# A change to a kernel

A Trainium2 kernel in raw Bass. Each change is traced through the code before it is run; then its result is given, and at the end why.

## The inputs

From the reference program:

~~~python
D_MODEL = 2048
BATCH = 1
SEQ = 512
DEPTH = 1
DEC_BATCH = 8
DEC_SEQ = 1
PAST_LEN = 4096
PAGE_SIZE = 128
D_MIX = D_MODEL
LRU_WIDTH = D_MIX // 2
LRU_HEADS = 8
LRU_BLOCK = LRU_WIDTH // LRU_HEADS
LRU_C = 8.0
CONV_W = 4
GDN_HEADS = 8
GDN_DK = 128
GDN_DV = (D_MIX - LRU_WIDTH) // GDN_HEADS
GDN_QK_WIDTH = GDN_HEADS * GDN_DK
GDN_V_WIDTH = GDN_HEADS * GDN_DV
GDN_CONV_DIM = 2 * GDN_QK_WIDTH + GDN_V_WIDTH
GDN_CHUNK = 64
IN_COLS = 2 * LRU_WIDTH + GDN_CONV_DIM + GDN_V_WIDTH + 2 * GDN_HEADS
N_MEM = 256
XA_HEADS = 4
XA_HEAD_DIM = D_MODEL // XA_HEADS
XA_WIDTH = XA_HEADS * XA_HEAD_DIM
D_FF = -(-8 * D_MODEL // (3 * 256)) * 256
EPS = 1e-6
kernel_name = 'hymba_rglru_gdn_memxattn_decoder_step'
F32 = jnp.float32
~~~

The reference program's inputs, by name, type and shape:

~~~text
x_prompt: float32 [1, 512, 2048]
x_sample: float32 [8, 1, 2048]
mem_prompt: float32 [1, 256, 2048]
state_lru_conv: float32 [1, 8, 3, 1024]
state_lru_h: float32 [1, 8, 1024]
state_gdn_conv: float32 [1, 8, 3, 3072]
state_gdn_S: float32 [1, 8, 8, 128, 128]
cache_mem_k: float32 [1, 8, 256, 4, 512]
cache_mem_v: float32 [1, 8, 256, 4, 512]
norm_mix_pre: float32 [1, 2048]
norm_mix_post: float32 [1, 2048]
w_in: float32 [1, 2048, 6160]
lru_conv_w: float32 [1, 4, 1024]
lru_conv_b: float32 [1, 1024]
lru_gate_x_w: float32 [1, 8, 128, 128]
lru_gate_x_b: float32 [1, 1024]
lru_gate_a_w: float32 [1, 8, 128, 128]
lru_gate_a_b: float32 [1, 1024]
lru_lambda: float32 [1, 1024]
gdn_conv_w: float32 [1, 4, 3072]
gdn_A_log: float32 [1, 8]
gdn_dt_bias: float32 [1, 8]
gdn_norm_w: float32 [1, 128]
w_out: float32 [1, 2048, 2048]
norm_xa_pre: float32 [1, 2048]
norm_xa_post: float32 [1, 2048]
norm_mem: float32 [1, 2048]
xa_wq: float32 [1, 2048, 2048]
xa_wk: float32 [1, 2048, 2048]
xa_wv: float32 [1, 2048, 2048]
xa_wo: float32 [1, 2048, 2048]
norm_ffn_pre: float32 [1, 2048]
norm_ffn_post: float32 [1, 2048]
ffn_w_gate: float32 [1, 2048, 5632]
ffn_w_up: float32 [1, 2048, 5632]
ffn_w_down: float32 [1, 5632, 2048]
~~~

## The kernel

This version passes the check below. Parts that the changes do not touch are left out, as marked.

~~~python
from contextlib import ExitStack
import itertools
import concourse.bass as bass
from concourse import mybir
from concourse.alu_op_type import AluOpType as ALU
ACT = mybir.ActivationFunctionType
AX_X = mybir.AxisListType.X
F32 = mybir.dt.float32
F32R = mybir.dt.float32r
P = 128
EPS = 1e-6
KS = 4
COLS = 256
RAW = 4
SPLIT = 2
class Gemm:
    def __init__(self, name, sources, iters, blocks, slabs, chunks, high, low, memory=False, tokens=None):
        self.tokens = tokens
        self.name, self.sources, self.iters, self.blocks, self.slabs = name, sources, iters, blocks, slabs
        self.chunks, self.high, self.low, self.memory = chunks, high, low, memory
# ... lines 21 to 33 left out
def loop(engine, first, end, body):
    if end - first == 1:
        body(first)
    elif end > first:
        with engine.Fori(first, end) as i:
            body(i)
def build(nc, i, o):
    D = i["w_out"].shape[2]
    SEQ = i["x_prompt"].shape[1]
    B = i["x_sample"].shape[0]
    T = SEQ + B
    HALF = T // 2
    NC = D // P
    W = i["lru_lambda"].shape[1]
    LC = W // P
    H = i["gdn_A_log"].shape[1]
    QKV = i["gdn_conv_w"].shape[2]
    GC = QKV // P
# ... lines 52 to 54 left out
    TT = SEQ // P
# ... lines 56 to 70 left out
    with ExitStack() as ctx:
# ... lines 72 to 94 left out
        def after(name, count):
            return sem(name), IN_SEQUENCE[name][1] + count
# ... lines 97 to 101 left out
        ident = sb("ident", [P, P])
        ones = sb("ones", [P, P])
# ... lines 104 to 108 left out
        CH = NC * T * 4
# ... lines 110 to 115 left out
        XH, XL, H0, H1, M0, W0 = (arena0 + k * CH for k in range(6))
# ... lines 117 to 119 left out
        W0 = M1 + CH
        SLAB = KS * COLS * 4
# ... lines 122 to 148 left out
        qkv = at("qkv", [P, GC * T], F32, H0)
# ... lines 150 to 152 left out
        lru_a = at("lru_a", [P, LC, T], F32, XH + CC * P * 4)
        lru_w = at("lru_w", [P, 2, LC, P], F32, XH + CC * P * 4)
        gate_a = at("gate_a", [P, LC, T], F32, XL)
        gate_x = at("gate_x", [P, LC, T], F32, XL + HT)
        HG = H // 2
        GT = HG * P * 4
        top = [XH]
        def more(name, shape, dt=F32):
            t = at(name, shape, dt, top[0])
            size = 4
            for n in shape[1:]:
# ... lines 164 to 181 stand in the diff
        lower = more("lower", [P, P])
# ... lines 183 to 190 stand in the diff
        head_row = more("head_row", [P, 2 * H, P])
        assert top[0] <= XH + CC * P * 4
        top[0] = CONV
        bg_rows = more("bg_rows", [P, T])
        bg = more("bg", [P, TT + 1, 40])
        SPW = LC + (TT + 1) * H
        sp = [more(f"softplus{k}", [P, SPW]) for k in range(6)]
        row_par = more("row_par", [P, 2, H])
        beta = more("beta", [P, (TT + 1) * H])
        gate = more("gate", [P, (TT + 1) * H])
        gc = more("gc", [P, TT * H])
        egc = more("egc", [P, TT * H])
        begc = more("begc", [P, TT * H])
        dgc = more("dgc", [P, TT * H])
        glast = more("glast", [P, TT * H])
        o_ms = more("o_ms", [P, TT * H])
# ... lines 207 to 212 left out
        top[0] = XH
# ... lines 214 to 227 left out
        top[0] = CONV
# ... lines 229 to 283 left out
        XH_ = i["cache_mem_k"].shape[3]
        DC = D // XH_ // P
        SCALE = float(D // XH_) ** -0.5
# ... lines 287 to 289 left out
        top[0] = H0
# ... lines 291 to 296 left out
        top[0] = CONV
# ... lines 298 to 308 left out
        ps = ctx.enter_context(nc.psum_tensor("ps", [P, 8, 512], F32))
# ... lines 310 to 316 left out
        def wide(w):
            def sources(it, j, s):
                return [(slice(0, 2 * COLS), cols(w, it, j, 2, 0, s * (KS // 2), KS // 2, 2 * COLS))]
            return sources
# ... lines 321 to 325 left out
        SL = NC // KS
# ... lines 327 to 333 left out
        DB = D // COLS
# ... lines 335 to 352 left out
        PARTS = [(0, 8), (8, 20), (28, 16)]
        assert sum(n for _, n in PARTS) == FF and 28 == HS and all(n % KS == 0 for _, n in PARTS)
        UNITS = []
        n = UP
        for p, (c0, cn) in enumerate(PARTS):
# ... lines 358 to 385 left out
        assert [c for n in range(UP, END) for c in SPLITS[n]] == list(range(FF))
# ... lines 387 to 396 left out
        for t, (rows, n, _) in enumerate(row_tiles):
            per = 4 if n == P else NC
            for c in range(0, NC, per):
# ... lines 400 to 403 left out
                turns.append((t, c, per, n, to))
# ... lines 405 to 409 left out
        ROOT_AT = 3 * TT + 1
        SCALE_AT = {ROOT_AT + 1 + 3 * n: MT + n for n in range(TT + 1)}
        assert max(SCALE_AT) < g_wk.iters * g_wk.blocks * g_wk.slabs
# ... lines 413 to 434 stand in the diff
            return next((c for c in range(NC) if p0 + 4 * c // 3 == p), None)
        O_BANK = g_out[0].acc(1) * 4
        def gemm_convolved(engine, split, g, after_block, first, second):
            def body(it, start=False, end=False):
                for j in range(g.blocks):
                    for s in range(SPLIT + (not (start and j == 0)), g.slabs + SPLIT):
                        if s == g.slabs + SPLIT - 1:
# ... lines 442 to 452 left out
        def _(pool):
            pool.memset(ones[:], 1.0).then_inc(sem("consts"), 1)
            pool.memset(ident[:], 0.0).then_inc(sem("consts"), 1)
# ... lines 456 to 459 left out
            for src, dst in (("state_lru_conv", "s_lru_conv"), ("state_gdn_conv", "s_gdn_conv")):
                pool.dma_start(o[dst][0, :, 0:TAPS - 2, :], i[src][0, :, 1:TAPS - 1, :]).then_inc(sem("stored"), 16)
# ... lines 462 to 474 left out
            for c0, cn, p_out, s_out in ((0, W, "p_lru_conv", "s_lru_conv"), (W, QKV, "p_gdn_conv", "s_gdn_conv")):
                pool.dma_start(o[p_out][0, 0], e[0:TAPS - 1, c0:c0 + cn]).then_inc(sem("stored"), 16)
                pool.dma_start(o[s_out][0, :, TAPS - 2, :], e[TAPS - 1:EDGE, c0:c0 + cn]).then_inc(sem("stored"), 16)
            pool.wait_ge(*after("gates", LC))
            pool.tensor_tensor(gate_x[:], gate_x[:], lx[:].rearrange("p (c t) -> p c t", t=T), ALU.mult).then_inc(sem("gated_x"), 1)
            pool.wait_ge(*after("lru_scanned", 1))
            pool.wait_ge(sem("stored"), 16 * 6)
            pool.memset(upper[:], 1.0).then_inc(sem("masks0"), 1)
            pool.memset(lower[:], 1.0).then_inc(sem("masks0"), 1)
            pool.memset(blocks_mask[:], 0.0).then_inc(sem("masks0"), 1)
            pool.memset(pair_mask[:], 0.0).then_inc(sem("masks0"), 1)
# ... lines 486 to 489 left out
            pool.memset(pair_mask[:, 1:P:2], 0.0).then_inc(sem("masks"), 1)
# ... lines 491 to 494 left out
            for l in range(LEVELS):
                r = 1 << l
                odd = blocks_mask[:, l].rearrange("p (q o r) -> p q o r", o=2, r=r)[:, :, 1, :]
# ... lines 498 to 504 left out
                                   pattern=[[2 * r, n], [0, r]], channel_multiplier=-1).then_inc(sem("masks"), 1)
            pool.tensor_tensor(gy[:], gy[:], lx[:], ALU.mult).then_inc(sem("lru_out"), 1)
# ... lines 507 to 541 stand in the diff
            pool.wait_ge(*after("h_rows", 2))
            pool.dma_start(o["p_lru_h"][0], h_rows[0:1, :]).then_inc(sem("stored"), 16)
# ... lines 544 to 547 left out
            def sum_squares(g, c0, tile):
                def block(it, first=False, end=False):
                    for j in range(g.blocks - end):
                        b = g.block(it, j)
                        v = tile[:].rearrange("p c t -> p (c t)")[:, bass.ds((it * g.blocks + j) * 2 * T, 2 * T)]
# ... lines 553 to 616 left out
            pool.wait_ge(sem("stored"), 16 * (6 + 2 + 2))
        @block_.sync
        def _(sp):
# ... lines 620 to 647 left out
            sp.wait_ge(sem("turned"), NC // 4)
# ... lines 649 to 675 left out
            def load_down(n):
                p, v, n0, _ = [u for u in UNITS if u[2] <= n][-1]
# ... lines 678 to 721 left out
        def _(act):
            def row_squares(tiles):
                for t in tiles:
                    rows, n, _ = row_tiles[t]
# ... lines 726 to 745 left out
                    act.wait_ge(sem("turned"), k + 1)
# ... lines 747 to 751 left out
            def gemm(g, evacuate, peel=0, final=None):
                last = g.name in (last_gemm.name, g_bg.name)
                taken, rest = evacuate if type(evacuate) is tuple else (None, evacuate)
# ... lines 755 to 803 left out
            def take_convolved(g, func, out, c0):
                def pad(m):
                    def evacuate(it, j):
                        b = acc_ready(g, it, j)
                        chunk = it * (2 * g.blocks) + (2 * j + m)
# ... lines 809 to 824 left out
                def activate(m):
                    def evacuate(it, j):
                        chunk = it * (2 * g.blocks) + (2 * j + m)
# ... lines 828 to 837 left out
            def take(g, func, out):
                def evacuate(it, j):
                    b = acc_ready(g, it, j)
                    for m in range(2):
                        chunk = it * (2 * g.blocks) + (2 * j + m)
# ... lines 843 to 857 left out
            act.activation(beta[:].rearrange("p (n h) -> p n h", h=H), bg[:, :, 0:H], ACT.Sigmoid).then_inc(sem("beta"), 1)
# ... lines 859 to 865 left out
            act.wait_ge(sem("stored"), 16 * 6)
            for c in range(2 * H):
                if c >= 2:
                    act.wait_ge(*after("l2_summed", c - 1))
                act.activation(l2_sq[:, c % 2], qkv[:, c * T:(c + 1) * T], ACT.Square).then_inc(sem("l2_squares"), 1)
# ... lines 871 to 876 left out
            act.activation(gate_a[:], gate_a[:], ACT.Tanh, scale=-0.5).then_inc(sem("lru_tanh"), 1)
# ... lines 878 to 881 left out
            act.activation(s_bg[:, 1], ps[:, 0, BH:2 * BH], ACT.Exp).then_inc(sem("s_bg_wide"), 1)
            act.wait_ge(*after("s_bg_wide", 1))
            act.wait_ge(sem("s_S_loaded"), 16 * B)
            for m in range(BH):
                ins = act.activation(s_S[:, m], s_S[:, m], ACT.Copy, scale=s_bg[:, 1, m:m + 1])
# ... lines 887 to 889 left out
            act.activation(s_t[:], s_t[:], ACT.Sqrt).then_inc(sem("s_root"), 1)
            act.wait_ge(*after("gc_ready", 1))
# ... lines 892 to 921 stand in the diff
            act.activation(o_root[:], o_ms[:], ACT.Sqrt).then_inc(sem("o_root"), 1)
            act.wait_ge(*after("lru_out", 1))
            halves = [(gy, 0), (gy, 1), (z, 0), (z, 1)]
            for g in range(2):
                act.wait_ge(*step("S_done", g, TT - 1))
            for k, (src, part) in enumerate(halves):
                if k >= 2:
                    act.wait_ge(*after("o_done", (k - 1) * H // 2))
                act.activation(x_high[:, 4 * k:4 * k + 4], src[:, part * 4 * T:(part + 1) * 4 * T].rearrange("p (c t) -> p c t", t=T),
                               ACT.Copy).then_inc(sem("mixed_high"), 1)
# ... lines 932 to 940 left out
            def take_branch(g, j):
# ... lines 942 to 946 left out
                act.activation(branch[g][:, 2 * j:2 * j + 2], acc, ACT.Copy).then_inc(sem("acc_taken"), 1)
# ... lines 948 to 998 left out
            def exponentials(h, t):
# ... lines 1000 to 1003 left out
                act.activation(probs[:, t], ps[:, h % 2 * 2 + t // 2, t % 2 * M:(t % 2 + 1) * M], ACT.Exp, bias=stats[:, 0, n:n + 1],
                               scale=SCALE, accum_out=stats[:, 1, n:n + 1]).then_inc(sem("exponentials"), 1)
# ... lines 1006 to 1023 left out
            act.activation(s_probs[0:B * XH_], ps[0:B * XH_, 0, 0:M], ACT.Exp, bias=s_stats[0:B * XH_, 1:2], scale=SCALE,
                           accum_out=s_stats[0:B * XH_, 2:3]).then_inc(sem("s_exp"), 1)
# ... lines 1026 to 1166 left out
        def _(dve):
# ... lines 1168 to 1210 left out
            def gemm(g, evacuate, peel=0):
                last = g.name in (last_gemm.name, g_bg.name)
                taken, rest = evacuate if type(evacuate) is tuple else (None, evacuate)
# ... lines 1214 to 1229 left out
            def convolve(g, c0, w0, wn, bias):
                def half(m):
                    def evacuate(it, j):
                        chunk = it * (2 * g.blocks) + (2 * j + m)
# ... lines 1234 to 1284 left out
            heads = x[:, LC:SPW].rearrange("p (n h) -> p n h", h=H)
# ... lines 1286 to 1313 left out
            dve.wait_ge(sem("stored"), 16 * 6)
# ... lines 1315 to 1333 left out
            def samples_start():
                for k, dst in enumerate((s_q, s_k, s_v)):
                    src = qkv[:].rearrange("p (c t) -> p t c", t=T)[:, SEQ:T, k * H:(k + 1) * H]
# ... lines 1337 to 1384 left out
            dve.wait_ge(sem("stored"), 16 * 6)
# ... lines 1386 to 1388 left out
            for c in range(2 * H):
# ... lines 1390 to 1392 left out
                dve.scalar_tensor_tensor(v, v, P ** -0.5 if c < H else 1.0, ps[:, b:b + 2, 0:HALF], ALU.mult, ALU.mult).then_inc(sem("normed"), 1)
            dve.wait_ge(*after("normed", 2 * H))
            dve.wait_ge(*after("beta", 1))
# ... lines 1396 to 1402 left out
            dve.tensor_tensor(dgc[:], ps[:, 4, TT * H:2 * TT * H], gc[:], ALU.subtract).then_inc(sem("gc_ready"), 1)
            dve.wait_ge(*after("gc_exps", 3))
            dve.wait_ge(*after("beta", 1))
            dve.tensor_tensor(begc[:], beta[:, 0:TT * H], egc[:], ALU.mult).then_inc(sem("gdn_small"), 1)
            for g in range(2):
                ins = dve.memset(S[g][:], 0.0)
# ... lines 1409 to 1413 left out
            dve.wait_ge(*after("S_clear", 1))
            dve.wait_ge(sem("masks"), 3 + LEVELS)
            def wide(t, n, g):
# ... lines 1417 to 1469 stand in the diff
                dve.wait_ge(*after("mixed_high", k + 1))
                if k == 1:
                    dve.wait_ge(sem("stored"), 16 * (6 + 2 + 2))
                dve.tensor_tensor(x_low[:, 4 * k:4 * k + 4], src[:, part * 4 * T:(part + 1) * 4 * T].rearrange("p (c t) -> p c t", t=T),
                                  x_high[:, 4 * k:4 * k + 4].bitcast(F32), ALU.subtract).then_inc(sem("mixed_low"), 1)
            for s in range(SPLIT):
                split_low(g_out[0], 0, s)
            for g in range(2):
                dve.wait_ge(*step("o_taken", g, TT - 1))
            dve.tensor_scalar(o_ms[:], o_ms[:], 1.0 / P, EPS, ALU.mult, ALU.add).then_inc(sem("o_ms"), 1)
# ... lines 1480 to 1758 left out
            def scale(u):
# ... lines 1760 to 1834 left out
        def _(pe):
# ... lines 1836 to 1844 left out
                    ins.then_inc(sem("turned"), 1)
# ... lines 1846 to 1938 left out
            pe.matmul(ps[:, 1, 0:BH], ones[:], s_t[:], start=True, stop=True).then_inc(sem("s_qk_ready"), 1)
# ... lines 1940 to 1946 left out
            pe.transpose(ps[0:BH, 6, P:2 * P], s_k[:], ident[:]).then_inc(sem("s_rows_ready"), 1)
            pe.wait_ge(*after("s_o_squares", 1))
            pe.matmul(ps[:, 5, 0:BH], ones[:], s_t[:], start=True, stop=True).then_inc(sem("s_o_summed"), 1)
# ... lines 1950 to 1957 left out
            pe.wait_ge(sem("masks"), 3 + LEVELS)
            pe.matmul(ps[:, 4, 0:TT * H], upper[:], gate[:, 0:TT * H], start=True, stop=True)
            pe.matmul(ps[:, 4, TT * H:2 * TT * H], ones[:], gate[:, 0:TT * H], start=True, stop=True).then_inc(sem("gc_summed"), 1)
            hx = lx[:].rearrange("p (c t) -> p c t", t=T)
            for k in range(2):
                for q in range(4):
                    ins = pe.transpose(ps[0:B + 1, 6 + k, q * P:(q + 1) * P], hx[:, 4 * k + q, SEQ - 1:T], ident[:])
                ins.then_inc(sem("h_turned"), 1)
            pe.wait_ge(*after("gdn_small", 1))
# ... lines 1967 to 2062 stand in the diff
            for h in range(H):
                pe.wait_ge(*after("o_normed", h + 1))
                if h >= 4:
                    pe.wait_ge(*after("o_done", h - 3))
                for n in range(TT):
                    c = (2 * H + h) * T + n * P
                    ins = pe.transpose(ps[:, O_BANK + h % 4, n * P:(n + 1) * P], qkv[:, c:c + P], ident[:])
                ins.then_inc(sem("o_turned"), 1)
            def group_summed(acc, bank, g, name):
# ... lines 2072 to 2083 left out
            def slab(g, p, ready=None):
                c0 = p % SL * KS
# ... lines 2086 to 2125 left out
            pe.wait_ge(sem("k_rows"), 16)
# ... lines 2127 to 2147 left out
            pe.wait_ge(sem("v_rows"), 16)
# ... lines 2149 to 2194 left out
            bank = g_o.acc(DB - 2) * 4
# ... lines 2196 to 2203 left out
            def products(n0, tiles, n, first=False):
                for s, k in enumerate(tiles):
# ... lines 2206 to 2210 left out
                    for j, (bank, (w, x)) in itertools.product(range(2 if first else 1), enumerate(PRODUCTS)):
# ... lines 2212 to 2220 left out
                        for half in ((j,) if first else range(2)):
                            kp = 2 * s + half
                            high, low = weight(w_hi[k], w, half), weight(w_lo[k], w, half)
# ... lines 2224 to 2234 left out
            def down_unit(p, w, n0, b, fresh=False):
                c0, cn = PARTS[p]
# ... lines 2237 to 2279 left out
def kernel(**inputs):
# ... lines 2281 to 2286 left out
    lc, lh, gc = (inputs[n].shape for n in ("state_lru_conv", "state_lru_h", "state_gdn_conv"))
# ... lines 2288 to 2296 left out
    ins = {n: nc.dram_tensor(f"in_{n}", a.shape, mb.dt.from_np(a.dtype), kind="ExternalInput").ap()
           for n, a in ((n, arrays[f"in_{n}"]) for n in inputs)}
# ... lines 2299 to 2302 left out
~~~

## The check

Each version is built for the chip and then run in the instruction-level simulator with its race detector on. The run must end, and the outputs must be finite and agree with the reference within bounds. A version can fail by a data race, a semaphore race, a deadlock, NaN or inf, wrong values, a read of memory that it has not written, or a refusal by the build. The simulator fills memory that was never written with NaN and refuses most reads of bytes that still belong to an earlier tile.

## Change 1, to the kernel above

~~~diff
--- before.py
+++ after.py
@@ -164,18 +164,12 @@
                 size *= n
             top[0] += (size + 31) // 32 * 32
             return t
-        half_t = [more(f"half_t{g}", [P, HG, P]) for g in range(2)]
-        vb = [more(f"vb{g}", [P, HG, P]) for g in range(2)]
-        kdec = [more(f"kdec{g}", [P, HG, P]) for g in range(2)]
-        kbg = [more(f"kbg{g}", [P, HG, P]) for g in range(2)]
-        grow = [more(f"grow{g}", [P, HG, P]) for g in range(2)]
-        inner = [more(f"inner{g}", [P, HG, P]) for g in range(2)]
-        qk = [more(f"qk{g}", [P, HG, P]) for g in range(2)]
-        inv_t = [more(f"inv_t{g}", [P, HG, P]) for g in range(2)]
-        keys = [more(f"keys{g}", [P, HG, P]) for g in range(2)]
-        values = [more(f"values{g}", [P, HG, P]) for g in range(2)]
-        inv = [more(f"inv{g}", [P, HG, P]) for g in range(2)]
-        S = [more(f"S{g}", [P, HG, P]) for g in range(2)]
+        def tiles(name):
+            return [more(f"{name}{g}", [P, HG, P]) for g in range(2)]
+        half_t, inv_t, inv, S = (tiles(n) for n in ("half_t", "inv_t", "inv", "S"))
+        vb, kdec, kbg, grow, inner, qk = ([tiles(f"{n}_even")] for n in ("vb", "kdec", "kbg", "grow", "inner", "qk"))
+        for t, n in ((vb, "vb"), (kdec, "kdec")):
+            t.append(tiles(f"{n}_odd"))
         LEVELS = 7
         blocks_mask = more("blocks_mask", [P, LEVELS, P])
         upper = more("upper", [P, P])
@@ -183,8 +177,14 @@
         pair_mask = more("pair_mask", [P, P])
         o_squares = more("o_squares", [P, 2, HG * P])
         h_rows = more("h_rows", [P, LC * P])
-        rest = XL + CH - top[0]
         assert top[0] <= XL + CH
+        top[0] = M0
+        for t, n in ((kbg, "kbg"), (grow, "grow"), (inner, "inner"), (qk, "qk")):
+            t.append(tiles(f"{n}_odd"))
+        assert top[0] <= M0 + LC * T * 4
+        top[0] = W0 + (RAW + 2 * SPLIT) * SLAB
+        gate_wide, decay = tiles("gate_wide"), tiles("decay")
+        assert top[0] <= nc.sbuf_usable_end
         top[0] = XH
         l2_sq = more("l2_sq", [P, 2, T])
         l2_root = more("l2_root", [P, T])
@@ -413,22 +413,34 @@
         x_order = [*range(TT // 2, TT), *range(TT // 2), TT]
         assert NC * M * 4 == TT // 2 * D * 4
         levels = range(LEVELS)
-        STEPS = {
-            "tensor": ["grow_ready", "k_turned", "kk_ready", "qk_ready", "v_turned"]
-            + ["half_ready0"] + [f"{n}{l}" for l in levels[1:] for n in ("half_ready", "inv_t_ready", "inv_ready") if (n, l) != ("inv_ready", LEVELS - 1)]
-            + ["wt_ready", "v_new_ready", "o_ready", "S_ready"],
-            "vector": ["differ", "differences", "k_rows", "v_rows", "inner", "qk"]
-            + ["half0", "inv_t0", "pairs", "inv0"]
-            + [f"{n}{l}" for l in levels[1:] for n in ("half", "inv_t", "inv") if (n, l) != ("inv", LEVELS - 1)] + ["S_done"],
-            "scalar": ["grow", "decays", "wt", "v_new", "o_taken"],
-            "pool": ["keys", "values", "gate_wide", "inner_low", "inner_beta", "qk_mask", "q_scaled"],
-        }
-        ENGINE_OF = {n: e for e, names in STEPS.items() for n in names}
+        BESIDE = {"tensor": {1: "grow_ready", 2: "kk_ready", 4: "k_turned", 5: "qk_ready", 6: "v_turned"},
+                  "vector": {1: "differ", 2: "distance", 3: "inner", 5: "qk"},
+                  "scalar": {1: "grow", 2: "decay", 4: "k_rows", 6: "v_rows"}}
+        LEVEL = {"tensor": (["half_ready"], ["inv_ready"], ["inv_t_ready"]), "vector": (["half"], [], ["inv_t"]), "scalar": ([], ["inv"], [])}
+        FIRST = {"tensor": ["half_ready0"], "vector": ["half0", "inv_t0"], "scalar": []}
+        STATE = {"tensor": (["wt_ready", "v_new_ready"], ["o_ready", "S_ready"]), "vector": ([], ["S_done"]), "scalar": (["wt", "v_new", "o_taken"], [])}
+        REST = {"tensor": [], "vector": ["pairs", "inv0"], "scalar": []}
+        def in_order(e):
+            out = [(k, 0) for k in [*BESIDE[e].values(), *FIRST[e], *REST[e]]]
+            for n in range(TT):
+                more_chunks = n + 1 < TT
+                for l in levels[1:]:
+                    ahead, turned, behind = LEVEL[e]
+                    out += [(f"{k}{l}", n) for k in ahead + (turned if l >= 2 else [])]
+                    out += [(BESIDE[e][l], n + 1)] if more_chunks and l in BESIDE[e] else []
+                    out += [(f"{k}{l}", n) for k in behind]
+                out += [(k, n) for k in STATE[e][0]] + [(k, n + 1) for k in FIRST[e] if more_chunks]
+                out += [(k, n) for k in STATE[e][1]] + [(k, n + 1) for k in REST[e] if more_chunks]
+            return out
+        COUNT = {e: {k: c + 1 for c, k in enumerate(in_order(e))} for e in BESIDE}
+        COUNT["pool"] = {(k, n): n * 5 + c + 1 for n in range(TT) for c, k in enumerate(("gate_wide", "low_beta", "inner_low", "qk_mask", "q_scaled"))}
+        ENGINE_OF = {k: e for e, counts in COUNT.items() for k, _ in counts}
         def chunk_sem(name, g):
             return sem(f"chunk_{ENGINE_OF[name]}{g}")
         def step(name, g, n):
-            names = STEPS[ENGINE_OF[name]]
-            return chunk_sem(name, g), n * len(names) + (names.index(name) + 1)
+            return chunk_sem(name, g), COUNT[ENGINE_OF[name]][name, n]
+        def column(c, n):
+            return qkv[:, c * T + n * P:c * T + (n + 1) * P]
         SLABS = DB * SL
         TURN0 = SLABS - XT
         def piece(p, p0):
@@ -507,35 +519,29 @@
             pool.wait_ge(sem("masks"), 3 + LEVELS)
             pool.wait_ge(*after("lru_scanned", 1))
             pool.wait_ge(*after("normed", 2 * H))
-            def chunk(n):
-                later = type(n) is not int
-                for g in range(2):
-                    for dst, c0, name, used in ((keys, H, "keys", "qk_ready"), (values, 2 * H, "values", "v_turned")):
-                        if later:
-                            pool.wait_ge(*step(used, g, n - 1))
-                        src = qkv[:].rearrange("p (c t) -> p c t", t=T)[:, c0 + g * HG:c0 + (g + 1) * HG, bass.ds(n * P, P)]
-                        pool.tensor_copy(dst[g][:], src).then_inc(chunk_sem(name, g), 1)
-                for g in range(2):
-                    heads = bass.ds(n * H + g * HG, HG)
-                    gw = gate[:, heads].rearrange("p (h a) -> p h a", a=1).to_broadcast([P, HG, P])
-                    up = upper[:].rearrange("p (a j) -> p a j", a=1).to_broadcast([P, HG, P])
-                    if later:
-                        pool.wait_ge(*step(f"inv_t_ready{LEVELS - 1}", g, n - 1))
-                    pool.tensor_tensor(inv[g][:], gw, up, ALU.mult).then_inc(chunk_sem("gate_wide", g), 1)
-                for g in range(2):
-                    heads = bass.ds(n * H + g * HG, HG)
-                    low = lower[:].rearrange("p (a j) -> p a j", a=1).to_broadcast([P, HG, P])
-                    up = upper[:].rearrange("p (a j) -> p a j", a=1).to_broadcast([P, HG, P])
-                    bw = beta[:, heads].rearrange("p (h a) -> p h a", a=1).to_broadcast([P, HG, P])
-                    pool.wait_ge(*step("decays", g, n))
-                    pool.tensor_tensor(inner[g][:], inner[g][:], low, ALU.mult).then_inc(chunk_sem("inner_low", g), 1)
-                    pool.wait_ge(*step("inner_low", g, n))
-                    pool.tensor_tensor(inner[g][:], inner[g][:], bw, ALU.mult).then_inc(chunk_sem("inner_beta", g), 1)
-                    pool.tensor_tensor(qk[g][:], qk[g][:], up, ALU.mult).then_inc(chunk_sem("qk_mask", g), 1)
-                    q = qkv[:].rearrange("p (c t) -> p c t", t=T)[:, g * HG:(g + 1) * HG, bass.ds(n * P, P)]
-                    pool.tensor_tensor(grow[g][:], grow[g][:], q, ALU.mult).then_inc(chunk_sem("q_scaled", g), 1)
-            chunk(0)
-            loop(pool, 1, TT, chunk)
+            def per_head(t, n, g):
+                return t[:, n * H + g * HG:n * H + (g + 1) * HG].rearrange("p (h a) -> p h a", a=1).to_broadcast([P, HG, P])
+            up, low = (t[:].rearrange("p (a j) -> p a j", a=1).to_broadcast([P, HG, P]) for t in (upper, lower))
+            for n in range(TT):
+                for g in range(2):
+                    if n:
+                        pool.wait_ge(*step("grow_ready", g, n - 1))
+                    pool.tensor_tensor(gate_wide[g][:], per_head(gate, n, g), up, ALU.mult).then_inc(chunk_sem("gate_wide", g), 1)
+                for g in range(2):
+                    if n >= 2:
+                        pool.wait_ge(*step("half_ready6", g, n - 2))
+                    pool.tensor_tensor(inner[n % 2][g][:], per_head(beta, n, g), low, ALU.mult).then_inc(chunk_sem("low_beta", g), 1)
+                for g in range(2):
+                    pool.wait_ge(*step("decay", g, n))
+                    pool.wait_ge(*step("low_beta", g, n))
+                    pool.tensor_tensor(inner[n % 2][g][:], inner[n % 2][g][:], decay[g][:], ALU.mult).then_inc(chunk_sem("inner_low", g), 1)
+                for g in range(2):
+                    if n >= 2:
+                        pool.wait_ge(*step("o_ready", g, n - 2))
+                    pool.tensor_tensor(qk[n % 2][g][:], decay[g][:], up, ALU.mult).then_inc(chunk_sem("qk_mask", g), 1)
+                for g in range(2):
+                    q = qkv[:].rearrange("p (c t) -> p c t", t=T)[:, g * HG:(g + 1) * HG, n * P:(n + 1) * P]
+                    pool.tensor_tensor(grow[n % 2][g][:], grow[n % 2][g][:], q, ALU.mult).then_inc(chunk_sem("q_scaled", g), 1)
             for g in range(2):
                 pool.wait_ge(*step("S_done", g, TT - 1))
                 pool.dma_start(o["p_gdn_S"][0, 0, g * HG:(g + 1) * HG].rearrange("h k v -> k h v"), S[g][:]).then_inc(sem("stored"), 16)
@@ -892,30 +898,73 @@
             act.activation(egc[:], gc[:], ACT.Exp).then_inc(sem("gc_exps"), 1)
             act.activation(glast[:], glast[:], ACT.Exp).then_inc(sem("gc_exps"), 1)
             act.activation(dgc[:], dgc[:], ACT.Exp).then_inc(sem("gc_exps"), 1)
-            def chunk(n):
+            def bank(k):
+                return ps[:, k, :].rearrange("p (h j) -> p h j", h=HG)
+            def by_head(dst, k, scale, n, g):
+                for h in range(HG):
+                    m = n * H + g * HG + h
+                    ins = act.activation(dst[g][:, h], ps[:, k, h * P:(h + 1) * P], ACT.Copy, scale=scale[:, m:m + 1])
+                return ins
+            def grow_taken(n):
                 for g in range(2):
                     act.wait_ge(*step("grow_ready", g, n))
-                    act.activation(grow[g][:], ps[:, 4 * g, :].rearrange("p (h j) -> p h j", h=HG), ACT.Exp).then_inc(chunk_sem("grow", g), 1)
-                    act.wait_ge(*step("differences", g, n))
-                    act.activation(inner[g][:], inner[g][:], ACT.Exp, scale=-1.0)
-                    act.activation(qk[g][:], qk[g][:], ACT.Exp).then_inc(chunk_sem("decays", g), 1)
+                    if n >= 2:
+                        act.wait_ge(*step("o_ready", g, n - 2))
+                    act.activation(grow[n % 2][g][:], bank(4 * g + 3), ACT.Exp).then_inc(chunk_sem("grow", g), 1)
+            def decays(n):
+                for g in range(2):
+                    act.wait_ge(*step("distance", g, n))
+                    act.activation(decay[g][:], decay[g][:], ACT.Exp, scale=-1.0).then_inc(chunk_sem("decay", g), 1)
+            def k_rows(n):
+                for g in range(2):
+                    act.wait_ge(*step("k_turned", g, n))
+                    if n >= 2:
+                        act.wait_ge(*step("S_ready", g, n - 2))
+                    by_head(kbg[n % 2], 4 * g + 3, begc, n, g)
+                    by_head(kdec[n % 2], 4 * g + 3, dgc, n, g).then_inc(chunk_sem("k_rows", g), 1)
+            def v_rows(n):
+                for g in range(2):
+                    act.wait_ge(*step("v_turned", g, n))
+                    by_head(vb[n % 2], 4 * g + 3, beta, n, g).then_inc(chunk_sem("v_rows", g), 1)
+            def solved(n):
+                for l in levels[1:]:
+                    if l >= 2:
+                        for g in range(2):
+                            act.wait_ge(*step(f"inv_ready{l}", g, n))
+                            act.activation(inv[g][:], bank(4 * g + 2), ACT.Copy).then_inc(chunk_sem(f"inv{l}", g), 1)
+                    if n + 1 < TT:
+                        if l == 1:
+                            grow_taken(n + 1)
+                        if l == 2:
+                            decays(n + 1)
+                        if l == 4:
+                            k_rows(n + 1)
+                        if l == 6:
+                            v_rows(n + 1)
+            def state(n):
                 for g in range(2):
                     act.wait_ge(*step("wt_ready", g, n))
-                    act.activation(kbg[g][:], ps[:, 4 * g + 3, :].rearrange("p (h j) -> p h j", h=HG), ACT.Copy, scale=-1.0).then_inc(chunk_sem("wt", g), 1)
+                    act.activation(kbg[n % 2][g][:], bank(4 * g + 2), ACT.Copy, scale=-1.0).then_inc(chunk_sem("wt", g), 1)
                 for g in range(2):
                     act.wait_ge(*step("v_new_ready", g, n))
-                    act.activation(vb[g][:], ps[:, 4 * g, :].rearrange("p (h j) -> p h j", h=HG), ACT.Copy).then_inc(chunk_sem("v_new", g), 1)
+                    act.activation(vb[n % 2][g][:], bank(4 * g), ACT.Copy).then_inc(chunk_sem("v_new", g), 1)
                 for g in range(2):
                     act.wait_ge(*step("o_ready", g, n))
-                    dst = qkv[:].rearrange("p (c t) -> p c t", t=T)[:, 2 * H + g * HG:2 * H + (g + 1) * HG, bass.ds(n * P, P)]
-                    if type(n) is not int:
+                    if n:
                         act.wait_ge(*step("o_taken", g, n - 1))
                     for h in range(HG):
+                        m = (g * HG + h) * TT + n
                         act.activation(o_squares[:, g, h * P:(h + 1) * P], ps[:, 4 * g + 1, h * P:(h + 1) * P], ACT.Square,
-                                       accum_out=o_ms[:, bass.ds((g * HG + h) * TT + n, 1)])
-                    act.activation(dst, ps[:, 4 * g + 1, :].rearrange("p (h j) -> p h j", h=HG), ACT.Copy).then_inc(chunk_sem("o_taken", g), 1)
-            chunk(0)
-            loop(act, 1, TT, chunk)
+                                       accum_out=o_ms[:, m:m + 1])
+                    dst = qkv[:].rearrange("p (c t) -> p c t", t=T)[:, 2 * H + g * HG:2 * H + (g + 1) * HG, n * P:(n + 1) * P]
+                    act.activation(dst, bank(4 * g + 1), ACT.Copy).then_inc(chunk_sem("o_taken", g), 1)
+            grow_taken(0)
+            decays(0)
+            k_rows(0)
+            v_rows(0)
+            for n in range(TT):
+                solved(n)
+                state(n)
             for s in range(SPLIT):
                 split_high(g_out[0], 0, s)
             act.wait_ge(*after("o_ms", 1))
@@ -1417,53 +1466,78 @@
                 return t[:, bass.ds(n * H + g * HG, HG)].rearrange("p (h a) -> p h a", a=1).to_broadcast([P, HG, P])
             def bank(k):
                 return ps[:, k, :].rearrange("p (h j) -> p h j", h=HG)
-            def chunk(n):
+            eye = ident[:].rearrange("p (a j) -> p a j", a=1).to_broadcast([P, HG, P])
+            mask = [blocks_mask[:, l].rearrange("p (a j) -> p a j", a=1).to_broadcast([P, HG, P]) for l in levels]
+            pairs = pair_mask[:].rearrange("p (a j) -> p a j", a=1).to_broadcast([P, HG, P])
+            def differ(n):
                 for g in range(2):
                     dve.wait_ge(*step("grow", g, n))
-                    dve.tensor_tensor(inv_t[g][:], bank(4 * g), wide(gc, n, g), ALU.subtract).then_inc(chunk_sem("differ", g), 1)
+                    if n:
+                        dve.wait_ge(*step("qk_mask", g, n - 1))
+                    dve.tensor_tensor(decay[g][:], bank(4 * g + 3), wide(gc, n, g), ALU.subtract).then_inc(chunk_sem("differ", g), 1)
+            def distance(n):
+                for g in range(2):
                     dve.wait_ge(*step("differ", g, n))
-                    dve.tensor_scalar(inner[g][:], inv_t[g][:], 0.0, None, ALU.max)
-                    dve.tensor_scalar(qk[g][:], inv_t[g][:], 0.0, None, ALU.min).then_inc(chunk_sem("differences", g), 1)
-                for g in range(2):
-                    dve.wait_ge(*step("k_turned", g, n))
-                    dve.tensor_tensor(kbg[g][:], bank(4 * g + 3), wide(begc, n, g), ALU.mult)
-                    dve.tensor_tensor(kdec[g][:], bank(4 * g + 3), wide(dgc, n, g), ALU.mult).then_inc(chunk_sem("k_rows", g), 1)
-                    dve.wait_ge(*step("v_turned", g, n))
-                    dve.tensor_tensor(vb[g][:], bank(4 * g), wide(beta, n, g), ALU.mult).then_inc(chunk_sem("v_rows", g), 1)
+                    dve.scalar_tensor_tensor(decay[g][:], decay[g][:], -1.0, decay[g][:], ALU.mult, ALU.max).then_inc(chunk_sem("distance", g), 1)
+            def inner_of(n):
                 for g in range(2):
                     dve.wait_ge(*step("kk_ready", g, n))
-                    dve.wait_ge(*step("inner_beta", g, n))
-                    dve.tensor_tensor(inner[g][:], bank(4 * g + 1), inner[g][:], ALU.mult).then_inc(chunk_sem("inner", g), 1)
+                    dve.wait_ge(*step("inner_low", g, n))
+                    dve.tensor_tensor(inner[n % 2][g][:], bank(4 * g + 3), inner[n % 2][g][:], ALU.mult).then_inc(chunk_sem("inner", g), 1)
+            def qk_of(n):
+                for g in range(2):
                     dve.wait_ge(*step("qk_ready", g, n))
                     dve.wait_ge(*step("qk_mask", g, n))
-                    dve.tensor_tensor(qk[g][:], bank(4 * g + 2), qk[g][:], ALU.mult).then_inc(chunk_sem("qk", g), 1)
-                eye = ident[:].rearrange("p (a j) -> p a j", a=1).to_broadcast([P, HG, P])
-                for l in range(LEVELS):
-                    mask = blocks_mask[:, l].rearrange("p (a j) -> p a j", a=1).to_broadcast([P, HG, P])
+                    dve.tensor_tensor(qk[n % 2][g][:], bank(4 * g + 3), qk[n % 2][g][:], ALU.mult).then_inc(chunk_sem("qk", g), 1)
+            def first_level(n):
+                for g in range(2):
+                    dve.wait_ge(*step("half_ready0", g, n))
+                    dve.tensor_tensor(half_t[g][:], bank(4 * g + 3), mask[0], ALU.mult).then_inc(chunk_sem("half0", g), 1)
+                    dve.wait_ge(*step("half0", g, n))
+                    dve.tensor_tensor(inv_t[g][:], half_t[g][:], eye, ALU.add).then_inc(chunk_sem("inv_t0", g), 1)
+            def first_inverse(n):
+                for g in range(2):
+                    dve.wait_ge(*step("inner", g, n))
+                    dve.tensor_tensor(inv[g][:], inner[n % 2][g][:], pairs, ALU.mult).then_inc(chunk_sem("pairs", g), 1)
+                    dve.wait_ge(*step("pairs", g, n))
+                    dve.tensor_tensor(inv[g][:], inv[g][:], eye, ALU.add).then_inc(chunk_sem("inv0", g), 1)
+            def solved(n):
+                for l in levels[1:]:
                     for g in range(2):
                         dve.wait_ge(*step(f"half_ready{l}", g, n))
-                        dve.tensor_tensor(half_t[g][:], bank(4 * g), mask, ALU.mult).then_inc(chunk_sem(f"half{l}", g), 1)
+                        dve.tensor_tensor(half_t[g][:], bank(4 * g), mask[l], ALU.mult).then_inc(chunk_sem(f"half{l}", g), 1)
+                    if n + 1 < TT:
+                        if l == 1:
+                            differ(n + 1)
+                        if l == 2:
+                            distance(n + 1)
+                        if l == 3:
+                            inner_of(n + 1)
+                        if l == 5:
+                            qk_of(n + 1)
                     for g in range(2):
-                        if l == 0:
-                            dve.wait_ge(*step("half0", g, n))
-                            dve.tensor_tensor(inv_t[g][:], half_t[g][:], eye, ALU.add).then_inc(chunk_sem("inv_t0", g), 1)
-                            pairs = pair_mask[:].rearrange("p (a j) -> p a j", a=1).to_broadcast([P, HG, P])
-                            dve.tensor_tensor(inv[g][:], inner[g][:], pairs, ALU.mult).then_inc(chunk_sem("pairs", g), 1)
-                            dve.wait_ge(*step("pairs", g, n))
-                            dve.tensor_tensor(inv[g][:], inv[g][:], eye, ALU.add).then_inc(chunk_sem("inv0", g), 1)
-                            continue
                         dve.wait_ge(*step(f"inv_t_ready{l}", g, n))
                         dve.tensor_tensor(inv_t[g][:], bank(4 * g + 1), inv_t[g][:], ALU.add).then_inc(chunk_sem(f"inv_t{l}", g), 1)
-                        if l < LEVELS - 1:
-                            dve.wait_ge(*step(f"inv_ready{l}", g, n))
-                            dve.tensor_tensor(inv[g][:], bank(4 * g + 2), inv[g][:], ALU.add).then_inc(chunk_sem(f"inv{l}", g), 1)
+            def state(n):
                 for g in range(2):
                     dve.wait_ge(*step("S_ready", g, n))
                     for h in range(HG):
-                        ins = dve.scalar_tensor_tensor(S[g][:, h], S[g][:, h], glast[:, bass.ds(n * H + (g * HG + h), 1)],
-                                                       ps[:, 4 * g + 2, h * P:(h + 1) * P], ALU.mult, ALU.add)
+                        m = n * H + g * HG + h
+                        ins = dve.scalar_tensor_tensor(S[g][:, h], S[g][:, h], glast[:, m:m + 1], ps[:, 4 * g + 2, h * P:(h + 1) * P], ALU.mult, ALU.add)
                     ins.then_inc(chunk_sem("S_done", g), 1)
-            loop(dve, 0, TT, chunk)
+            differ(0)
+            distance(0)
+            inner_of(0)
+            qk_of(0)
+            first_level(0)
+            first_inverse(0)
+            for n in range(TT):
+                solved(n)
+                if n + 1 < TT:
+                    first_level(n + 1)
+                state(n)
+                if n + 1 < TT:
+                    first_inverse(n + 1)
             halves = [(gy, 0), (gy, 1), (z, 0), (z, 1)]
             def mixed_low(k):
                 src, part = halves[k]
@@ -1967,96 +2041,117 @@
             pe.wait_ge(*after("S_clear", 1))
             pe.wait_ge(sem("s_S_new"), BH // 4)
             pe.wait_ge(*after("h_rows", 2))
+            pe.wait_ge(*after("normed", 2 * H))
             def heads(g):
                 return ((h, slice(h * P, (h + 1) * P)) for h in range(HG))
-            def chunk(n):
-                later = type(n) is not int
-                for g in range(2):
-                    b = 4 * g
-                    if later:
-                        pe.wait_ge(*step("v_new", g, n - 1))
+            def grow_of(n):
+                for g in range(2):
                     pe.wait_ge(*step("gate_wide", g, n))
-                    pe.matmul(ps[:, b, :], ones[:], inv[g][:], start=True, stop=True).then_inc(chunk_sem("grow_ready", g), 1)
-                    pe.wait_ge(*step("keys", g, n))
-                    if later:
-                        pe.wait_ge(*step("wt", g, n - 1))
+                    if n:
+                        pe.wait_ge(*step("half0", g, n - 1))
+                    pe.matmul(ps[:, 4 * g + 3, :], ones[:], gate_wide[g][:], start=True, stop=True).then_inc(chunk_sem("grow_ready", g), 1)
+            def kk_of(n):
+                for g in range(2):
+                    pe.wait_ge(*step("grow", g, n))
+                    pe.wait_ge(*step("differ", g, n))
                     for h, c in heads(g):
-                        ins = pe.transpose(ps[:, b + 3, c], keys[g][:, h], ident[:])
+                        k = column(H + g * HG + h, n)
+                        ins = pe.matmul(ps[:, 4 * g + 3, c], k, k, start=True, stop=True)
+                    ins.then_inc(chunk_sem("kk_ready", g), 1)
+            def k_turn(n):
+                for g in range(2):
+                    pe.wait_ge(*step("inner", g, n))
+                    for h, c in heads(g):
+                        ins = pe.transpose(ps[:, 4 * g + 3, c], column(H + g * HG + h, n), ident[:])
                     ins.then_inc(chunk_sem("k_turned", g), 1)
-                    if later:
-                        pe.wait_ge(*step("o_taken", g, n - 1))
-                    for h, c in heads(g):
-                        ins = pe.matmul(ps[:, b + 1, c], keys[g][:, h], keys[g][:, h], start=True, stop=True)
-                    ins.then_inc(chunk_sem("kk_ready", g), 1)
-                    if later:
-                        pe.wait_ge(*step("S_done", g, n - 1))
-                    for h, c in heads(g):
-                        q = qkv[:, bass.ds(n * P + (g * HG + h) * T, P)]
-                        ins = pe.matmul(ps[:, b + 2, c], keys[g][:, h], q, start=True, stop=True)
-                    ins.then_inc(chunk_sem("qk_ready", g), 1)
-                for g in range(2):
-                    b = 4 * g
-                    pe.wait_ge(*step("values", g, n))
-                    pe.wait_ge(*step("differences", g, n))
-                    pe.wait_ge(*step("grow", g, n))
-                    for h, c in heads(g):
-                        ins = pe.transpose(ps[:, b, c], values[g][:, h], ident[:])
-                    ins.then_inc(chunk_sem("v_turned", g), 1)
-                for l in range(LEVELS):
-                    for g in range(2):
-                        b = 4 * g
-                        if l == 0:
-                            pe.wait_ge(*step("v_rows", g, n))
-                            pe.wait_ge(*step("inner", g, n))
-                        else:
-                            pe.wait_ge(*step(f"inv_t{l - 1}", g, n))
-                        for h, c in heads(g):
-                            ins = pe.matmul(ps[:, b, c], inner[g][:, h], inv_t[g][:, h] if l else ident[:], start=True, stop=True)
-                        ins.then_inc(chunk_sem(f"half_ready{l}", g), 1)
-                    for g in range(2):
-                        if l == 0:
-                            continue
-                        b = 4 * g
-                        pe.wait_ge(*step(f"inv{l - 1}", g, n))
-                        pe.wait_ge(*step(f"half{l}", g, n))
-                        for h, c in heads(g):
-                            ins = pe.matmul(ps[:, b + 1, c], inv[g][:, h], half_t[g][:, h], start=True, stop=True)
-                        ins.then_inc(chunk_sem(f"inv_t_ready{l}", g), 1)
-                        if l < LEVELS - 1:
-                            if l == 1:
-                                pe.wait_ge(*step("qk", g, n))
-                            for h, c in heads(g):
-                                ins = pe.matmul(ps[:, b + 2, c], half_t[g][:, h], inv[g][:, h], start=True, stop=True)
-                            ins.then_inc(chunk_sem(f"inv_ready{l}", g), 1)
-                for g in range(2):
-                    b = 4 * g
-                    pe.wait_ge(*step(f"inv_t{LEVELS - 1}", g, n))
+            def qk_of(n):
+                for g in range(2):
                     pe.wait_ge(*step("k_rows", g, n))
                     for h, c in heads(g):
-                        ins = pe.matmul(ps[:, b + 3, c], kbg[g][:, h], inv_t[g][:, h], start=True, stop=True)
+                        ins = pe.matmul(ps[:, 4 * g + 3, c], column(H + g * HG + h, n), column(g * HG + h, n), start=True, stop=True)
+                    ins.then_inc(chunk_sem("qk_ready", g), 1)
+            def v_turn(n):
+                for g in range(2):
+                    pe.wait_ge(*step("qk", g, n))
+                    for h, c in heads(g):
+                        ins = pe.transpose(ps[:, 4 * g + 3, c], column(2 * H + g * HG + h, n), ident[:])
+                    ins.then_inc(chunk_sem("v_turned", g), 1)
+            def first_level(n):
+                for g in range(2):
+                    pe.wait_ge(*step("v_rows", g, n))
+                    for h, c in heads(g):
+                        ins = pe.transpose(ps[:, 4 * g + 3, c], inner[n % 2][g][:, h], ident[:])
+                    ins.then_inc(chunk_sem("half_ready0", g), 1)
+            def solved(n):
+                for l in levels[1:]:
+                    for g in range(2):
+                        pe.wait_ge(*step(f"inv_t{l - 1}", g, n))
+                        if l == 1 and n:
+                            pe.wait_ge(*step("v_new", g, n - 1))
+                        for h, c in heads(g):
+                            ins = pe.matmul(ps[:, 4 * g, c], inner[n % 2][g][:, h], inv_t[g][:, h], start=True, stop=True)
+                        ins.then_inc(chunk_sem(f"half_ready{l}", g), 1)
+                        if l >= 2:
+                            if l >= 3:
+                                pe.wait_ge(*step(f"inv{l - 1}", g, n))
+                            elif n:
+                                pe.wait_ge(*step("S_done", g, n - 1))
+                            for h, c in heads(g):
+                                ins = pe.transpose(ps[:, 4 * g + 2, c], inv_t[g][:, h], ident[:])
+                            ins.then_inc(chunk_sem(f"inv_ready{l}", g), 1)
+                    if n + 1 < TT:
+                        if l == 1:
+                            grow_of(n + 1)
+                        if l == 2:
+                            kk_of(n + 1)
+                        if l == 4:
+                            k_turn(n + 1)
+                        if l == 5:
+                            qk_of(n + 1)
+                        if l == 6:
+                            v_turn(n + 1)
+                    for g in range(2):
+                        pe.wait_ge(*step(f"half{l}", g, n))
+                        pe.wait_ge(*step(f"inv{l if l >= 2 else 0}", g, n))
+                        if l == 1 and n:
+                            pe.wait_ge(*step("o_taken", g, n - 1))
+                        for h, c in heads(g):
+                            ins = pe.matmul(ps[:, 4 * g + 1, c], inv[g][:, h], half_t[g][:, h], start=True, stop=True)
+                        ins.then_inc(chunk_sem(f"inv_t_ready{l}", g), 1)
+            def state(n):
+                for g in range(2):
+                    pe.wait_ge(*step(f"inv_t{LEVELS - 1}", g, n))
+                    for h, c in heads(g):
+                        ins = pe.matmul(ps[:, 4 * g + 2, c], kbg[n % 2][g][:, h], inv_t[g][:, h], start=True, stop=True)
                     ins.then_inc(chunk_sem("wt_ready", g), 1)
                 for g in range(2):
-                    b = 4 * g
                     pe.wait_ge(*step("wt", g, n))
-                    if later:
-                        pe.wait_ge(*step("S_done", g, n - 1))
                     for h, c in heads(g):
-                        pe.matmul(ps[:, b, c], inv_t[g][:, h], vb[g][:, h], start=True, stop=False)
-                        ins = pe.matmul(ps[:, b, c], kbg[g][:, h], S[g][:, h], start=False, stop=True)
+                        pe.matmul(ps[:, 4 * g, c], inv_t[g][:, h], vb[n % 2][g][:, h], start=True, stop=False)
+                        ins = pe.matmul(ps[:, 4 * g, c], kbg[n % 2][g][:, h], S[g][:, h], start=False, stop=True)
                     ins.then_inc(chunk_sem("v_new_ready", g), 1)
-                for g in range(2):
-                    b = 4 * g
+                if n + 1 < TT:
+                    first_level(n + 1)
+                for g in range(2):
                     pe.wait_ge(*step("v_new", g, n))
                     pe.wait_ge(*step("q_scaled", g, n))
+                    pe.wait_ge(*step("qk", g, n))
                     for h, c in heads(g):
-                        pe.matmul(ps[:, b + 1, c], grow[g][:, h], S[g][:, h], start=True, stop=False)
-                        ins = pe.matmul(ps[:, b + 1, c], qk[g][:, h], vb[g][:, h], start=False, stop=True)
+                        pe.matmul(ps[:, 4 * g + 1, c], grow[n % 2][g][:, h], S[g][:, h], start=True, stop=False)
+                        ins = pe.matmul(ps[:, 4 * g + 1, c], qk[n % 2][g][:, h], vb[n % 2][g][:, h], start=False, stop=True)
                     ins.then_inc(chunk_sem("o_ready", g), 1)
                     for h, c in heads(g):
-                        ins = pe.matmul(ps[:, b + 2, c], kdec[g][:, h], vb[g][:, h], start=True, stop=True)
+                        ins = pe.matmul(ps[:, 4 * g + 2, c], kdec[n % 2][g][:, h], vb[n % 2][g][:, h], start=True, stop=True)
                     ins.then_inc(chunk_sem("S_ready", g), 1)
-            chunk(0)
-            loop(pe, 1, TT, chunk)
+            grow_of(0)
+            kk_of(0)
+            k_turn(0)
+            qk_of(0)
+            v_turn(0)
+            first_level(0)
+            for n in range(TT):
+                solved(n)
+                state(n)
             for g in range(2):
                 pe.wait_ge(*step("S_done", g, TT - 1))
                 pe.wait_ge(*step("o_taken", g, TT - 1))
~~~

### Trace

1. Hunks in order.
 - Tiles: `half_t, inv_t, inv, S` come first from XH, then six `_even` pairs, then `vb`/`kdec` odd. `keys`/`values` are gone. Odd `kbg, grow, inner, qk` go to M0. `gate_wide`, `decay` go above the weight slabs.
 - Counts: `STEPS` becomes `COUNT[e][name, n]`; `column(c, n)` is added.
 - Pool: the dynamic loop becomes four static trips with five increments per group.
 - ACT: takes over `k_rows`, `v_rows` and the `inv` copies.
 - DVE: one distance in `decay`, levels interleaved with chunk n+1.
 - PE: bank 4g+3 carries all side work, and `inv` comes from a transpose in bank 4g+2.

2. Are the semaphore values those each engine reaches? TT = 4.
 - PE prologue: grow_ready 1, kk_ready 2, k_turned 3, qk_ready 4, v_turned 5, half_ready0 6. The calls are `grow_of, kk_of, k_turn, qk_of, v_turn, first_level`, the same order.
 - PE trip 0: half_ready1 7, grow_ready(1) 8, inv_t_ready1 9, half_ready2 10, inv_ready2 11, kk_ready(1) 12, inv_t_ready2 13. `solved` issues exactly these.
 - PE state: wt_ready, v_new_ready, half_ready0(n+1), o_ready, S_ready, in both places.
 - DVE: differ 1, distance 2, inner 3, qk 4, half0 5, inv_t0 6, pairs 7, inv0 8. Then half1 9, differ(1) 10, inv_t1 11. At the end of a trip the order is half0, inv_t0, S_done, pairs, inv0, as called.
 - ACT: grow 1, decay 2, k_rows 3, v_rows 4, then grow(1) 5, inv2 6, decay(1) 7. In the code, level 2 takes `inv2` before `decays`.
 - Pool: n*5 + 1..5 in code order.
 - Trip 3 adds no n+1 names on either side. Each semaphore has one incrementing engine per g.

3. Bank 4g+3 for one chunk: does each new write follow the last read? grow_ready is read by ACT `grow`, then by DVE `differ`, which waits `grow`, so the two readers never meet in the bank. `kk_of` waits both. `k_turn` waits `inner`, `qk_of` waits `k_rows`, `v_turn` waits `qk`, `first_level` waits `v_rows`, and the next `grow_of` waits `half0` of n-1. Every link is a named wait.

4. Banks 4g, 4g+1, 4g+2.
 - Bank 4g: half_ready1 waits `v_new` n-1; later levels wait `inv_t{l-1}`, counted after `half{l-1}`. v_new_ready follows the wait on `inv_t6`.
 - Bank 4g+1: level 1 waits `o_taken` n-1; o_ready follows `inv_t6`.
 - Bank 4g+2: level 2 waits `S_done` n-1, levels 3 to 6 wait `inv{l-1}`. wt_ready follows `inv6`, and S_ready follows `wt`.
 - Each start/stop pair closes before the next head's `start=True`, so clearing the bank's has_written bits hurts no open group.

5. Is `inv` the right matrix at each level? Level 1 uses `inv0`. At level 2, PE transposes `inv_t` after `inv_t1`, ACT copies it, and the product waits `inv2`. At level 6 it waits `inv6`. ACT's overwrite waits inv_ready{l}, sent after the preceding product was consumed. DVE's `pairs` for n+1 follows its wait on inv_t_ready6. The data is level l-1's inverse, as the recurrence needs.

6. `inv_t` is rewritten by DVE `first_level(n+1)` while PE is in state n. Could v_new_ready(n) still be reading it? The write follows `half_ready0(n+1)`, issued after the v_new products. The Trainium skill's TensorE page says MATMULs complete in program order, so the increment covers those reads.

7. Double buffers, trip n = 2 (even again).
 - Pool `low_beta` waits `half_ready6` of 0; DVE's `pairs` read of chunk 0 precedes that, since PE waited `inv0`.
 - `qk_mask` and `grow` each wait `o_ready` of 0.
 - `k_rows` waits `S_ready` of 0 for both groups, and `v_rows` follows on the same engine.
 - Single buffers: gate_wide waits grow_ready n-1; `differ` waits qk_mask n-1 before overwriting `decay`.

8. Does dropping the clamps change values? `scalar_tensor_tensor(decay, decay, -1.0, decay, mult, max)` gives |d|. Exp with scale -1 is exp(-|d|). Below the diagonal, with non-positive gates, d ≥ 0; above it d ≤ 0, so both earlier clamped forms agree with it. Masks follow in `inner_low` and `qk_mask`.

9. Same-engine reads after writes. The skill's VectorE page warns that DRAIN does not make these safe. `distance` waits `differ`, `inv_t0` waits `half0`, and the second `inv` operation waits `pairs`. Updates of `inv_t` and `S` pass through a PE wait on the earlier count. ACT writes `dgc` and later uses it as a scale in `k_rows`; DVE waited `gc_exps` 3 before `gdn_small`, PE waited that, and `k_turned` returns it to ACT. `begc` and `beta` travel the same path.

10. Removed copies: PE now reads `qkv` itself. The new `pe.wait_ge(*after("normed", 2 * H))` covers q and k. ACT writes the output over v's chunk n after `o_ready(n)`, while `v_turn(n+1)` reads other columns. All operands are SBUF or PSUM of legal engines, and Pool touches no PSUM.

11. Deadlock in a middle trip, n = 1. grow_of(2) needs gate_wide(2), after q_scaled(1), which needs only decay(1). `differ(2)` needs ACT grow(2), in its level 1. `decays(2)` waits distance(2), DVE's level 2. inner_low(2) needs half_ready6(0). qk_mask(2) needs o_ready(0). v_rows(2) comes after inv6, already issued. No wait points forward.

12. Space and overlap.
 - XH holds 24 tiles before and after, so masks and `h_rows` stay put. `S` moves to XH+12288..16384, over the end of `head_row` (6240..14432). The printed DVE code waits `normed` 2H before clearing `S`; how `head_row` is read is left out.
 - What lines 214 to 227 place at XH is left out as well.
 - M0: 8 × 2048 = 16384 ≤ 8 × 520 × 4 = 16640, under its assert. Its tenant is not printed. If it is `lx`, Pool's last use precedes its loop and PE's `hx` transposes precede grow_ready(0), which gates the odd `low_beta`.
 - `gate_wide` and `decay` add 8192 bytes past the slabs. The base, and where CONV lies, are not printed, so no total can be formed; an assert guards the end.

13. Weighing. Counts, bank reuse, buffers and arithmetic all close. What remains is placement whose tenants are left out: M0, the bytes past the slabs, and the moved `S`. The riskiest new access is DVE's rewrite of `inv_t` during state n, closed by `dve.wait_ge(*step("half_ready0", g, n))`. The forecast is a pass, with an unseen overlap as the main doubt.

Verdict before the run: it passes the check (chance of passing: 77 in 100).

### Result

The version failed with a data race.

~~~text
RaceCondition: Single-core race (core 0)
WRITE(x_high_57) without proper synchronization with prior op READ(S0_86) that updates stored to 112, but this WRITE only waited on stored >= 96. The prior op is SDMA packets on SWDGE queue 0 (qPoolDynamic) engines 0,1,2,3,4,5,6,7,8,9,10,11,12,13,14,15 (#16 on engine 0).
Prior Instruction I-426 :  PL DMACopy wait:S[chunk_vector0]>=84 out=[dt.float32@out_p_gdn_S_set:[[128, 128], [16384, 4], [1, 128]]] in=[dt.float32@S0_86_set:[[512, 128], [128, 4], [1, 128]]] queue=qPoolDynamic mode=Copy oob_is_err=True cce_op=AluOpType.bypass single_packet=False ant_dge_precooked=False  update:S[stored]+=16
Current Instruction I-3629 : ACT Activation out=[dt.float32r@x_high_57_set+2080:[[8320, 128], [1, 2080]]] in=[dt.float32@gy_72_set+2080:[[4160, 128], [1, 2080]], 0, 1, 0] func=ActivationFunctionType.Copy  update:S[scalar_steps]++1
~~~

## Trying a fix

Pool's DMA I-426 reads `S0` into `p_gdn_S` and raises `stored` to 112; ACT's Copy I-3629 writes `x_high` from element 2080, the k = 1 quarter, having waited only for 96. Its `S_done` waits order the compute, not the DMA. The line `half_t, inv_t, inv, S = ...` sets this off: `S` moves from XH+45056..49152 to XH+12288..16384. If `x_high` likely starts at XH, quarter 1 covers 8320..16640, hence `S0` and `S1`. Formerly `S` lay under quarter 1 of `x_low`, if that likely starts at XL, and `mixed_low` has the store wait there. ACT needs that wait before k = 1. It must be 160, as two `h_rows` DMAs share the semaphore and could fill 128 early. DVE's wait stays for `h_rows`. Moving `S` back would shift sixteen tiles.

~~~diff
--- before.py
+++ after.py
@@ -977,4 +977,6 @@
                 if k >= 2:
                     act.wait_ge(*after("o_done", (k - 1) * H // 2))
+                if k == 1:
+                    act.wait_ge(sem("stored"), 16 * (6 + 2 + 2))
                 act.activation(x_high[:, 4 * k:4 * k + 4], src[:, part * 4 * T:(part + 1) * 4 * T].rearrange("p (c t) -> p c t", t=T),
                                ACT.Copy).then_inc(sem("mixed_high"), 1)
~~~

The wait at 160 covers both `S` DMAs before ACT writes quarter 1; quarter 0 ends at 8320, below `S`. Pool issues those stores after `S_done` and `h_rows`, neither of which needs `mixed_high`, so no cycle is seen. The count is the one DVE already uses. No address moves. What remains is a second overlap hidden so far, in M0 or past the slabs, whose later tenants are not printed. A pass is likely. Chance of passing: 83 in 100.

The patched version passed the check.

The patched version's pass shows that ACT's wait at 160 closes the race; it was not run on a chip. This cures the fault and keeps the new layout, but ACT's quarter 1 now waits for the `S` and `h_rows` stores. The bases of `x_high` and `x_low` stand on left-out lines and were inferred; the message itself shows only that quarter 1 of `x_high` overlaps `S0`. DVE's own wait is now implied by its wait for `mixed_high` 2; removing it was not tested.

## Why change 1 failed

The deciding rule is on the Trainium skill's DMA page: a transfer is finished only once its full completion count has arrived. `S_done` shows that `S` is computed, not that the DMA has read it. Before the change, DVE's wait on `stored` at k == 1 likely protected the old bytes of `S`. A chip could store overwritten state in `p_gdn_S` (not run).

The trace in hindsight. Step 12 went wrong. It computed "`S` moves to XH+12288..16384" correctly, then compared it only with the earlier tenant `head_row`. It noted that some tenants of XH are left out, but it named neither the later tenant `x_high`, whose copies are printed, nor the last reader of `S`, the Pool DMA into `o["p_gdn_S"]`. The unchanged total of 24 tiles showed only that the masks and `h_rows` stay put, and it said nothing about the new place of `S`.

The printed code gave the clue: DVE waits for `stored` at 160 before `x_low` at k == 1, and no printed ACT line before the `x_high` copies does so. The patched version adds that wait on ACT, so the new place itself was allowed.

Step 13 called the `S` placement a doubt but ranked the `inv_t` rewrite as the riskiest access, so the doubt was never followed. The counts in step 2 hold: 8 + 3 × 21 + 13 = 84, the value in the message.

To carry over. When a hand-placed buffer changes its position in a shared arena, compute its old and new bytes, and for each later tenant of the new bytes find what orders its writes after the buffer's last uses, the read of an outgoing DMA included. A wait on the buffer's producer does not cover that DMA, and the old position's wait may sit on another engine.
